# A change to a kernel

A Trainium2 kernel in Tile. Each change is traced through the code before it is run; then its result is given, and at the end why.

## The inputs

From the reference program:

~~~python
D_MODEL = 1024
BATCH = 1
SEQ = 512
DEPTH = 1
MEM_LEN = 256
HEAD_DIM = 64
CONV_CH = D_MODEL // 4
ATTN_HEADS = (3 * D_MODEL // 4) // HEAD_DIM
ATTN_WIDTH = ATTN_HEADS * HEAD_DIM
MIX_WIDTH = CONV_CH + ATTN_WIDTH
IN_WIDTH = 2 * CONV_CH + 3 * ATTN_WIDTH
CONV_KERNEL = 31
DILATED_BRANCHES = ((128, 1), (512, 4), (2048, 16))
ROPE_THETA = 10000.0
MEM_HEADS = 4
MEM_HEAD_DIM = D_MODEL // MEM_HEADS
N_GROUPS = 4
EXPERTS_PER_GROUP = 8
N_EXPERTS = N_GROUPS * EXPERTS_PER_GROUP
TOP_K = 2
EXPERT_FF = D_MODEL // 2
DISPATCH_BLOCK = 256
NORM_EPS = 1e-6
LN_EPS = 1e-5
kernel_name = 'hybrid_conv_dilated_attn_hmoe_encoder'
_drawn_inputs = setup_inputs
def setup_inputs(seed: int = 0) -> dict:
    key = jax.random.key(seed)
    ks = jax.random.split(key, 26)
    f32 = jnp.float32
    D = D_MODEL
    def nrm(k, shape, scale):
        return jax.random.normal(k, shape, f32) * scale
    def gain(k, shape):
        return 1.0 + 0.02 * jax.random.normal(k, shape, f32)
    return {
        'x': jax.random.normal(ks[0], (BATCH, SEQ, D), f32),
        'mem': jax.random.normal(ks[1], (BATCH, MEM_LEN, D), f32),
        'positions': jnp.arange(SEQ, dtype=jnp.int32),
        'mix_norm_g': gain(ks[2], (DEPTH, D)),
        'w_in': nrm(ks[3], (DEPTH, D, IN_WIDTH), D ** -0.5),
        'conv_dw_w': nrm(ks[4], (DEPTH, CONV_KERNEL, CONV_CH), CONV_KERNEL ** -0.5),
        'conv_dw_b': nrm(ks[5], (DEPTH, CONV_CH), 0.02),
        'conv_ln_g': gain(ks[6], (DEPTH, CONV_CH)),
        'conv_ln_b': nrm(ks[7], (DEPTH, CONV_CH), 0.02),
        'conv_out_g': gain(ks[8], (DEPTH, CONV_CH)),
        'attn_out_g': gain(ks[9], (DEPTH, ATTN_WIDTH)),
        'w_out': nrm(ks[10], (DEPTH, MIX_WIDTH, D), MIX_WIDTH ** -0.5),
        'xattn_norm_g': gain(ks[11], (DEPTH, D)),
        'mem_norm_g': gain(ks[12], (DEPTH, D)),
        'w_xq': nrm(ks[13], (DEPTH, D, D), D ** -0.5),
        'w_xk': nrm(ks[14], (DEPTH, D, D), D ** -0.5),
        'w_xv': nrm(ks[15], (DEPTH, D, D), D ** -0.5),
        'w_xo': nrm(ks[16], (DEPTH, D, D), D ** -0.5),
        'moe_norm_g': gain(ks[17], (DEPTH, D)),
        'w_group': nrm(ks[18], (DEPTH, D, N_GROUPS), D ** -0.5),
        'b_group': nrm(ks[19], (DEPTH, N_GROUPS), 0.01),
        'w_router': nrm(ks[20], (DEPTH, D, N_EXPERTS), D ** -0.5),
        'b_router': nrm(ks[21], (DEPTH, N_EXPERTS), 0.01),
        'w1': nrm(ks[22], (DEPTH, N_EXPERTS, D, EXPERT_FF), D ** -0.5),
        'w3': nrm(ks[23], (DEPTH, N_EXPERTS, D, EXPERT_FF), D ** -0.5),
        'w2': nrm(ks[24], (DEPTH, N_EXPERTS, EXPERT_FF, D), EXPERT_FF ** -0.5),
        'final_norm_g': gain(ks[25], (D,)),
    }
def setup_inputs(seed=0):
    import zlib
    import numpy as np
    out = dict(_drawn_inputs(seed))
    spreads = {}
    factors = {'conv_ln_g': 3.106,
     'conv_ln_b': 4.205,
     'conv_out_g': 3.412,
     'attn_out_g': 2.676,
     'xattn_norm_g': 8.0,
     'mem_norm_g': 7.333,
     'b_group': 28.408,
     'b_router': 46.112,
     'final_norm_g': 7.909,
     'moe_norm_g': 8.0}
    for name, (base, spread) in spreads.items():
        noise = np.random.default_rng([zlib.crc32(name.encode()), seed]).standard_normal(out[name].shape)
        drawn = base * np.exp(spread * noise) if base else spread * noise
        out[name] = __import__('jax').numpy.asarray(drawn.astype(out[name].dtype))
    for name, factor in factors.items():
        out[name] = (out[name] * factor).astype(out[name].dtype)
    return out
~~~

## The kernel

This version passes the check below. Parts that the changes do not touch are left out, as marked.

~~~python
from contextlib import ExitStack, contextmanager, nullcontext
import numpy as np
import concourse.bass as bass
import concourse.tile as tile
from concourse import mybir
F32 = mybir.dt.float32
F32R = mybir.dt.float32r
I32 = mybir.dt.int32
BF = mybir.dt.bfloat16
AF = mybir.ActivationFunctionType
ALU = mybir.AluOpType
AX = mybir.AxisListType
PSUM = bass.MemoryType.PSUM
S = 512
D = 1024
NT = S // 128
DC = D // 128
# ... lines 18 to 23 left out
NE = 32
NG = 4
FF = 512
CAP = 64
# ... lines 28 to 30 left out
V_XA, V_MEM, V_MOE, V_DW, V_DB, V_LG, V_LB, V_CO, V_AO, V_FN, V_MIX, V_N = 0, 8, 16, 24, 86, 88, 90, 92, 94, 100, 108, 116
# ... lines 32 to 48 left out
    for _ in range(5):
# ... lines 50 to 54 left out
def rows(ap, n):
    return bass.AP(tensor=ap.tensor, offset=ap.offset, ap=[[0, 128], [1, n]])
def rows2(ap):
    return bass.AP(tensor=ap.tensor, offset=ap.offset, ap=[[2, 128], [256, 4], [1, 2]])
def swapped(c):
    return c & 4 | (c & 1) << 1 | c >> 1 & 1
class K:
# ... lines 62 to 67 left out
        if self.dbg is not None and name in self.dbg:
            self.nc.sync.dma_start(self.dbg[name], ap)
    def ps(self, tag, shape=(128, 512), dt=F32):
        return self.psum.tile(list(shape), dt, tag=tag, name=f"ps_{tag}", bufs=self.PSB[tag])
    def copy(self, out, in_):
        self.flip ^= 1
        if self.flip:
            self.nc.scalar.activation(out, in_, AF.Copy)
        else:
            self.nc.vector.tensor_copy(out, in_)
# ... lines 78 to 93 left out
    def queued(self):
# ... lines 95 to 97 left out
        last = {}
        E = mybir.EngineType
        for i in traced[n:]:
            if i.engine in (E.PE, E.Activation, E.DVE, E.Pool) and not isinstance(i, mybir.InstDMACopy):
                if i.engine in last:
                    self.tc.add_manual_dep(i, last[i.engine].name, mybir.DependencyInfo(
                        mybir.DependencyClass.NoSync, mybir.DependencyReason.DATA), reason="queued")
                last[i.engine] = i
    def mm(self, *args, **kw):
        ins = self.nc.tensor.matmul(*args, **kw)
        return self.tc.keep_in_program_order(ins) if self.ordered else ins
# ... lines 109 to 111 left out
    def mm3(self, out, lhs, rhs, first, last):
        mm = self.mm
        (lh, ll), (rh, rl) = lhs, rhs
        mm(out, lh, rh, start=first, stop=False)
        mm(out, lh, rl, start=False, stop=False)
        mm(out, ll, rh, start=False, stop=last)
# ... lines 118 to 128 left out
            hi = pool.tile([128, 4, 256], F32R, name="whi", tag="whi")
            lo = pool.tile([128, 4, 256], F32R, name="wlo", tag="wlo")
# ... lines 131 to 151 left out
    def setup(self, ctx):
        nc, tc, a = self.nc, self.tc, self.a
        self.PSB = {"pj": 2, "tr": 2, "s": 2, "o": 1, "m": 1}
        self.psum = ctx.enter_context(tc.tile_pool(name="psum", bufs=1, space=PSUM))
        cp = self.cp = ctx.enter_context(tc.tile_pool(name="consts", bufs=1))
# ... lines 157 to 162 left out
        self.inv, self.ident, self.slot = early[:, 0:32], early[:, 32:160], early[:, C_SLOT - C_INV:C_W - C_INV]
        self.ones = cp.tile([128, 128], F32, name="ones")
        self.mhalf = cp.tile([128, 8], F32, name="mhalf")
        self.VT = cp.tile([128, V_N], F32, name="vt")
# ... lines 167 to 215 left out
    def begin(self):
# ... lines 217 to 232 left out
        self.hT = (hi, lo)
# ... lines 234 to 243 left out
        def part(ps, g, c):
            p = ps[c % 4][:, (c // 4) * 256:(c // 4) * 256 + 256]
            sl = slice(g * 256, g * 256 + 256)
            self.split(p, hi[:, c, sl], lo[:, c, sl], scale=self.VT[:, V_MIX + c:V_MIX + c + 1])
        def products(g, out, k, which):
            for i in range(2):
                (lh, ll), (rh, rl) = self.tok(self.hT, k, 2 * g + i), w(k)
# ... lines 251 to 255 left out
        with self.queued():
            p = self.ps("pj")
            for i in range(WARM):
                nc.tensor.matmul(p, warm, warm[:].unsqueeze(1).to_broadcast([128, 4, 128]), start=True, stop=True)
            ps = [self.ps(tag) for tag in ("tr", "s", "tr", "s")]
            out = [self.ps("pj") for _ in range(2)]
# ... lines 262 to 274 left out
            ps = [self.ps(tag) for tag in ("o", "m", "tr", "s")]
            out += [self.ps(tag) for tag in ("tr", "s")]
# ... lines 277 to 304 left out
    def tok(self, T, k, t):
        sl = slice(t * 128, t * 128 + 128)
        hi, lo = T
        return hi[:, k, sl], (lo[k // 4][:, k % 4, sl] if isinstance(lo, list) else lo[:, k, sl])
    def conv_products(self):
# ... lines 310 to 316 left out
        for t in range(NT):
            dg = self.at.tile([128, 128], F32, name="dg", tag="ru")
            nc.vector.tensor_scalar(dg, self.ident, self.rs0[:, t:t + 1], 0.5, op0=ALU.mult, op1=ALU.mult)
            nc.tensor.matmul(p[:, t * 128:t * 128 + 128], self.ones, dg, start=True, stop=True)
# ... lines 321 to 323 left out
        for m in range(2):
            p = self.ps("pj")
            for k in range(DC):
                self.mm3(p, wg(k, m * 128, m * 128 + 128), (self.hT[0][:, k, :], self.hT[1][:, k, :]), k == 0, k == DC - 1)
# ... lines 328 to 331 left out
        for m in range(2):
            p = self.ps("pj")
            for k in range(DC):
                self.mm3(p, wa(k, m * 128, m * 128 + 128), (self.hT[0][:, k, :], self.hT[1][:, k, :]), k == 0, k == DC - 1)
            nc.vector.tensor_tensor(self.cpad[:, m, 15:15 + S], p, sg[:, m, :], op=ALU.mult)
    def conv_depthwise(self):
        nc = self.nc
        self.cacc = self.cv.tile([128, 2, S], F32, name="sg")
        w = lambda k, m: self.VT[:, V_DW + 2 * k + m:V_DW + 2 * k + m + 1]
        b = lambda m: self.VT[:, V_DB + m:V_DB + m + 1]
# ... lines 342 to 361 left out
    def conv_finish(self):
# ... lines 363 to 365 left out
        for t in range(NT):
            p = self.ps("m")
            for m in range(2):
                nc.tensor.transpose(p[:, m * 128:m * 128 + 128], self.cacc[:, m, t * 128:t * 128 + 128], self.ident)
# ... lines 370 to 378 left out
        for m in range(2):
            p = self.ps("m")
            for t in range(NT):
                nc.tensor.transpose(p[:, t * 128:t * 128 + 128], z[t][:, m * 128:m * 128 + 128], self.ident)
            nc.vector.tensor_scalar(zz2[:, m, :], p, self.VT[:, V_LG + m:V_LG + m + 1], self.VT[:, V_LB + m:V_LB + m + 1],
                                    op0=ALU.mult, op1=ALU.add)
        for m in range(2):
# ... lines 386 to 388 left out
            self.split(zz2[:, m, :], hi[:, m, :], lo[:, m, :], scale=self.VT[:, V_CO + m:V_CO + m + 1])
# ... lines 390 to 400 left out
    def project_pair(self, j):
        w = self.pair_weights(j)
        out = []
        for t in range(NT):
            p = self.ps("pj")
            for k in range(DC):
                self.mm3(p[:, 0:256], self.tok(self.hT, k, t), w(k), k == 0, k == DC - 1)
            out.append(self.rotated(p, t))
        return out
    def rotated(self, p, t):
# ... lines 411 to 414 left out
        cos = self.cs[:, t, :].unsqueeze(1).to_broadcast([128, 8, 32])
        sin = self.sn[:, t, :].unsqueeze(1).to_broadcast([128, 8, 32])
# ... lines 417 to 423 left out
    def project_v(self, g, w=None):
        w = w or self.v_weights(g)
        out = []
        for t in range(NT):
            p = self.ps("pj")
            for k in range(DC):
                self.mm3(p[:, 0:256], self.tok(self.hT, k, t), w(k), k == 0, k == DC - 1)
            v = self.at.tile([128, 256], F32, name="v", bufs=8)
            self.nc.scalar.activation(v, p[:, 0:256], AF.Copy, scale=self.rs0[:, t:t + 1])
            out.append(v)
        return out
    def pair_operands(self, qr):
        nc = self.nc
        own = (slice(0, 64), slice(64, 128))
# ... lines 438 to 440 left out
        for src, hi in ((0, qs), (2, ks)):
            p = self.ps("tr")
            for t in range(NT):
                nc.tensor.transpose(p[:, t * 128:t * 128 + 128], qr[t][:, src:src + 2, :].rearrange("p x f -> p (x f)"),
                                    self.ident)
            for i in range(2):
                a, b = own[i], own[1 - i]
                nc.scalar.activation(hi[i][a, :], p[a, :], AF.Copy)
                if src == 0:
                    nc.vector.tensor_tensor(hi[i][b, :], p[a, :], hi[i][a, :].bitcast(F32), op=ALU.subtract)
                else:
                    nc.scalar.activation(hi[i][b, :], p[a, :], AF.Copy)
                    nc.vector.tensor_tensor(kl[i][a, :], p[a, :], hi[i][a, :].bitcast(F32), op=ALU.subtract)
        return [(qs[i], ks[i], kl[i]) for i in range(2)]
    def low_keys(self):
# ... lines 456 to 458 left out
        for i in range(2):
            b = slice(64 - 64 * i, 128 - 64 * i)
# ... lines 461 to 483 left out
    def head_transposed(self, ws):
        pt = []
        for t in range(NT):
            p2 = self.ps("tr")
            for kt in range(NT):
                self.nc.tensor.transpose(p2[:, kt * 128:kt * 128 + 128], ws[t][:, kt * 128:kt * 128 + 128], self.ident)
            if t % 2 == 0:
                pt.append(self.at.tile([128, NT, 256], F32, name="pt", bufs=4))
            self.copy(pt[-1][:, :, (t % 2) * 128:(t % 2) * 128 + 128], p2.rearrange("p (a b) -> p a b", a=NT))
        return pt
    def attend_out(self, j, pts, v):
# ... lines 495 to 503 left out
        self.split(o, self.aT[0][:, 2 + j, :], self.aT[1][:, 2 + j, :], scale=self.VT[:, V_AO + j:V_AO + j + 1])
# ... lines 505 to 513 left out
    def column_sums(self, src, name):
        p = self.ps("m")
        for t in range(NT):
            self.nc.tensor.matmul(p[:, t:t + 1], src[:, t * 128:t * 128 + 128], self.ones[:, 0:1], start=True, stop=True)
# ... lines 518 to 520 left out
    def mem_transposed(self):
        nc = self.nc
        m = [self.wst.tile([128, D], F32, name="mem", tag="wst") for _ in range(2)]
# ... lines 524 to 530 left out
        self.rsqrt(rs, ss, 1.0 / D, 1e-6)
        for t in range(2):
            nc.scalar.activation(m[t], m[t], AF.Copy, scale=rs[:, t:t + 1])
        for c in range(DC):
            p = self.ps("m")
            for t in range(2):
                nc.tensor.transpose(p[:, t * 128:t * 128 + 128], m[t][:, c * 128:c * 128 + 128], self.ident)
            self.split(p[:, 0:ML], T[:, 0, c, :], T[:, 1, c, :], scale=self.VT[:, V_MEM + c:V_MEM + c + 1])
        self.memT = T
    def mem_keys(self):
        T = self.memT
        self.KT = self.act.tile([128, 2, DC, ML], F32R, name="KmT", tag="act")
        for u in range(4):
            w = self.wunit([(self.a["w_xk"][0], u * 256, 256)])
            for m in range(2):
                p = self.ps("pj")
# ... lines 547 to 549 left out
    def mem_values(self, u):
        T = self.memT
        if u == 0:
            self.Vm = self.act.tile([128, 2, 2, D], F32R, name="Vm", tag="act")
        w = self.wunit([(self.a["w_xv"][0], u * 256, 256)])
        for t in range(2):
            p = self.ps("pj")
# ... lines 557 to 560 left out
    def mix_unit(self, u, w, t, at={}):
        nc = self.nc
        p = self.ps(("pj", "s")[t % 2])
# ... lines 564 to 569 left out
    def cross_unit(self, u, w, t, at={}):
        p = self.ps(("pj", "s")[t % 2])
# ... lines 572 to 577 left out
    def residual(self, name, unit, tiles, pool, before=None):
# ... lines 579 to 587 left out
        tiles(lambda u, t, at={}: unit(u, w[u - 2], t, at), drop)
    def half_transposed(self, t, b, tag, between=None):
        p = self.ps(tag)
        for c in range(4):
            if c == 2 and between:
                between()
# ... lines 594 to 599 left out
    def mix_out(self, pool):
# ... lines 601 to 603 left out
        lo = [self.xk.tile([128, 4, S], F32R, name="h2T_lo", tag="x8", bufs=4) for _ in range(2)]
        ss = self.sf.tile([128, NT, 2], F32, name="ss2", bufs=1)
        def half_done(t, b):
            p = self.half_transposed(t, b, "tr")
            sl = slice(t * 128, t * 128 + 128)
            self.split(p, hi[:, b * 4:b * 4 + 4, sl], lo[b][:, :, sl])
# ... lines 610 to 623 left out
        self.rsqrt(self.rs2, self.rs2, 1.0 / D, 1e-6)
# ... lines 625 to 628 left out
    def cross_queries(self, h):
# ... lines 630 to 633 left out
        ps = [self.ps(tag) for tag in (("o", "m") if h == 0 else ("pj", "pj"))]
        n = 2 if h == 0 else 1
        for i in range(n):
            sl = slice(i * S // n, (i + 1) * S // n)
            for m in range(2):
                for k in range(DC):
                    self.mm3(ps[m][:, sl], w(k, m * 128, m * 128 + 128),
                             (self.h2T[0][:, k, sl], self.h2T[1][k // 4][:, k % 4, sl]), k == 0, k == DC - 1)
# ... lines 642 to 644 left out
    def cross_softmax(self, h):
        nc = self.nc
        pw = []
        for t in range(NT):
            p = self.ps("s")
            for c in range(2):
                cc = 2 * h + c
                q, sl = self.qT[h // 2], slice(t * 128, t * 128 + 128)
                qq = (q[:, 0, cc % 4, sl], q[:, 1, cc % 4, sl])
# ... lines 654 to 666 left out
    def cross_turned(self, pw):
        nc = self.nc
        pts = []
        for kt in range(2):
            p = self.ps("tr")
            for t in range(NT):
                nc.tensor.transpose(p[:, t * 128:t * 128 + 128], pw[t][:, kt * 128:kt * 128 + 128], self.ident)
# ... lines 674 to 678 left out
    def cross_values(self, h, pts):
        if h == 0:
            self.oT = [self.xk.tile([128, 2, DC, 128], F32R, name="oT", tag="x8", bufs=4) for _ in range(NT)]
# ... lines 682 to 690 left out
    def cross_out(self, loads):
# ... lines 692 to 696 left out
        self.G = self.xm.tile([128, NT, NE], F32, name="G")
        self.M = self.xm.tile([128, NT, NE], BF, name="M")
        self.RK = self.xm.tile([128, NT, NE], F32, name="RK")
        lgs = self.rt.tile([128, NT, 36], F32, name="lg", bufs=1)
        hTs, logits, ranks = {}, {}, {}
        def turned(t, b, between=None):
            p = self.half_transposed(t, b, "tr", between)
            hTs[t, b] = hT = self.rh.tile([128, 4, 128], F32, name="hmT")
            copied = nc.scalar.activation(hT, p, AF.Copy)
            with self.behind(copied):
                self.half_squares(self.rw, t, b, ss)
        def routed(t, b):
            hT = hTs.pop((t, b))
            if b == 0:
                logits[t] = self.ps(("m", "o")[t % 2])
            for k in range(4):
                self.mm(logits[t][:, 0:36], hT[:, k, :], self.wr[:, b * 4 + k, :], start=b == 0 and k == 0,
                        stop=b == 1 and k == 3)
            if b == 1:
                self.oT[t] = None
                self.hm.append(self.xk.tile([128, 2, D], F32R, name="hm", tag="x8", bufs=4))
                ranks[t] = self.route_tile(t, logits.pop(t), ss, rs, lgs)
        def tiles(unit, drop):
            do = lambda f, *args: (lambda: f(*args))
            rank = lambda t: ranks[t]()
            with self.in_order():
# ... lines 723 to 736 left out
                add, self.gathered = self.first_gather()
# ... lines 738 to 750 left out
    def route_tile(self, t, p, ss, rs, lgs):
# ... lines 752 to 757 left out
        self.rsqrt(r, r, 1.0 / D, 1e-6)
        lg = lgs[:, t, :]
        V.scalar_tensor_tensor(lg, p[:, 0:36], r, self.br, op0=ALU.mult, op1=ALU.add)
        rev = self.C[:, C_REV - C_LT:C_REV - C_LT + NE]
        gl, el = lg[:, 0:NG], lg[:, NG:NG + NE]
        def keys(v, m, n, name):
            k, key = one(name + "k"), row(name + "key", n)
            V.scalar_tensor_tensor(key, v, m, rev[:, 0:n], op0=ALU.is_equal, op1=ALU.mult)
# ... lines 766 to 774 left out
        em = row("em", NE)
        by_group = lambda v: v.rearrange("p (g e) -> p g e", g=NG)
        masked(by_group(em), by_group(el), pen[:].unsqueeze(2).to_broadcast([128, NG, NE // NG]), m1)
        key1, k1 = keys(em, m1, NE, "a")
        no1 = row("no1", NE)
        V.tensor_scalar(no1, key1, k1, -2.0 * BIG, op0=ALU.is_equal, op1=ALU.mult)
        masked(em, em, no1, m2)
        key2, k2 = keys(em, m2, NE, "b")
        oh2 = row("oh2", NE)
        V.tensor_scalar(oh2, key2, k2, None, op0=ALU.is_equal)
        M = self.M[:, t, :]
        V.scalar_tensor_tensor(M, no1, 0.0, oh2, op0=ALU.is_lt, op1=ALU.add)
        with self.tc.high_priority(offset=-60 if t < NT - 1 else 0):
            h = self.xacc[:, t, :]
            for b in range(2):
                c = slice(b * 512, b * 512 + 512)
# ... lines 791 to 795 left out
                else:
                    hn = self.rh.tile([128, 512], F32, name="hn", tag="hmT")
                    nc.scalar.activation(parts(hn[:]), turned, AF.Copy, scale=r)
# ... lines 799 to 813 left out
        def rank():
            p = self.ps(("m", "o")[t % 2])
            for t0 in range(t):
                self.mm(p[:, 0:NE], self.onesb, self.M[:, t0, :], start=t0 == 0, stop=False)
            self.mm(p[:, 0:NE], self.LTb, M, start=t == 0, stop=True)
            V.scalar_tensor_tensor(self.RK[:, t, :], p[:, 0:NE], 1.0, M, op0=ALU.add, op1=ALU.mult)
        return rank
    def counts(self):
        nc = self.nc
        p = self.ps("o")
        for t in range(NT):
            nc.tensor.matmul(p[:, 0:NE], self.onesb, self.M[:, t, :], start=t == 0, stop=t == NT - 1)
        cm = self.xm.tile([128, 1], F32, name="cm")
        nc.vector.tensor_reduce(cm, p[:, 0:NE], AX.X, ALU.max)
# ... lines 828 to 831 left out
    def load(self, count=1):
        for _ in range(count):
            n = self.loaded
            while n in FIRST:
                n += 1
            if n >= len(PIECES):
                return
            self.loaded = n + 1
            left = len(PIECES) - n
            if left > 4:
                self.fetch(n, self.region(n))
            elif left == 1:
                for j in range(2):
                    for k in range(4):
                        c0 = 512 + j * 256
                        w = self.a["w2"][0, NE - 2:NE, k * 128:k * 128 + 128, c0:c0 + 256]
                        self.nc.sync.dma_start(self.last_piece(j, k), w.rearrange("e p f -> p e f"))
    def fetch(self, n, to):
        pr, kind, k, e = PIECES[n]
        if e is None:
            w = self.a["w2"][0, 2 * pr:2 * pr + 2, k * 128:k * 128 + 128, 0:512].rearrange("e p f -> p e f")
            self.nc.sync.dma_start(to, w)
            return
        w = self.a[("w1", "w3", "w2")[kind]][0, 2 * pr + e]
        if kind < 2:
# ... lines 857 to 860 left out
    def load_first(self, i):
        n = FIRST[i]
        self.first[n] = to = self.wsp.tile([128, 2, 512], F32, name="first", tag=("whi", "wlo")[i > 1])
        self.fetch(n, to[:])
    def region(self, n):
        return self.ring[(n - sum(f < n for f in FIRST)) % len(self.ring)]
    def piece(self, *which):
        n = PIECES.index(which)
        return self.first.pop(n)[:] if n in FIRST else self.region(n)
    def last_piece(self, j, k):
        r = self.region(len(PIECES) - 4 + 2 * j + k // 2)
        return r[:, k % 2, :].rearrange("p (e f) -> p e f", e=2)
    def hot(self, oh, d, t):
        self.nc.vector.tensor_tensor(oh[:, t, :].rearrange("p (e s) -> p e s", s=CAP),
                                     self.iota[:].unsqueeze(1).to_broadcast([128, 4, CAP]),
                                     self.RK[:, t, 4 * d:4 * d + 4].unsqueeze(2).to_broadcast([128, 4, CAP]), op=ALU.is_equal)
    def take(self, p, oh, cc, t, start, stop):
        for i in range(2):
            self.mm(p[:, cc % 2 * 256:cc % 2 * 256 + 256], self.hm[t][:, i, cc * 128:cc * 128 + 128], oh[:, t, :],
                    start=start and i == 0, stop=stop and i == 1)
    def put(self, xT, p, cc):
        g = self.gmo[:, swapped(cc):swapped(cc) + 1]
        src = p[:, cc % 2 * 256:cc % 2 * 256 + 256]
        if cc // 2 % 2:
            self.nc.scalar.activation(xT[cc // 4][:, cc % 4, :], src, AF.Copy, scale=g)
        else:
            self.nc.vector.tensor_scalar(xT[cc // 4][:, cc % 4, :], src, g, None, op0=ALU.mult)
    def slots(self):
        return (self.mr.tile([128, NT, 4 * CAP], F32R, name="onehot", bufs=1),
                lambda: [self.wsp.tile([128, 4, 4 * CAP], F32, name="xT", tag="whi") for _ in range(2)])
    def first_gather(self):
        oh, xT = self.slots()
        ps = [self.ps(tag) for tag in ("tr", "s", "s", "tr")]
        def add(t, chunks=range(DC)):
            if chunks[0] == 0:
                self.hot(oh, 0, t)
            for cc in chunks:
                self.take(ps[cc // 2], oh, cc, t, t == 0 and cc % 2 == 0, t == NT - 1 and cc % 2 == 1)
        def end():
            x = xT()
            put = lambda chunks: [self.put(x, ps[cc // 2], cc) for cc in chunks]
            def rest():
                add(NT - 1, range(DC // 2, DC))
                put(range(DC // 2, DC))
# ... lines 905 to 912 stand in the diff
                    self.take(p, oh, cc, t, t == 0, t == NT - 1)
            for cc in (2 * b, 2 * b + 1):
                self.put(xT, p, cc)
    def by_expert(self):
        nc = self.nc
        p = self.ps("m")
        for t in range(NT):
            self.turn(p[0:NE, t * 128:t * 128 + 128], self.RK[:, t, :])
        self.RT = self.mx.tile([128, S], BF, name="rkT")
        nc.gpsimd.memset(self.RT, 0.0)
        nc.vector.tensor_copy(self.RT[0:NE, :], p[0:NE, :])
        self.idb = self.mx.tile([128, NE], BF, name="idb")
        nc.vector.tensor_copy(self.idb, self.ident[:, 0:NE])
        self.Ghl = self.mx.tile([128, NT, NE // 4, 2, 4], F32R, name="ghl")
        for t in range(NT):
            G = self.G[:, t, :].rearrange("p (d e) -> p d e", e=4)
            self.split(G, self.Ghl[:, t, :, 0, :], self.Ghl[:, t, :, 1, :])
    def slot_gates(self, d, oh):
        gt = self.sm.tile([128, 2], F32, name="gt", bufs=2)
        for j in range(2):
            p = self.ps(("o", "m")[j])
            for t in range(NT):
                self.mm(p[:, 0:8], oh[:, t, j * 128:j * 128 + 128], self.Ghl[:, t, d].rearrange("p i e -> p (i e)"),
                        start=t == 0, stop=t == NT - 1)
            for i in range(2):
                q, e = slice(i * 64, i * 64 + 64), 2 * j + i
# ... lines 939 to 988 stand in the diff
                for i in range(2):
                    self.mm(ps[h][i * 64:i * 64 + 64, :], hT[:, k, i * 64:i * 64 + 64], w[i][:, h, :],
                            start=k == 0, stop=k == 3)
            self.load(2)
        out = []
        for h in range(2):
            ys = self.wsp.tile([128, 2, 512], F32R, name="ys", tag="wlo")
            self.gated(ys, ps[h], gt, 512)
            out.append(ys)
        return out
    def gated(self, ys, p, gt, n, before=None):
        nc = self.nc
        nc.scalar.activation(ys[:, 0, 0:n], p[:, 0:n], AF.Copy, scale=gt)
        if before:
            before()
        nc.vector.scalar_tensor_tensor(ys[:, 1, 0:n], p[:, 0:n], gt, ys[:, 0, 0:n].bitcast(F32), op0=ALU.mult,
                                       op1=ALU.subtract)
    def outputs(self, w, hT, gt, n, ys, before=None):
        p = self.ps("s")
        for k in range(4):
            for i in range(2):
                self.mm(p[i * 64:i * 64 + 64, 0:n], hT[:, k, i * 64:i * 64 + 64], w(i, k),
# ... lines 1011 to 1016 stand in the diff
            then(t)
    def scatter_tile(self, t, parts, c0, n, tags):
        ops = [(ct, ys[:, i, 0:n]) for ct, ys in parts for i in range(2)]
        p = self.ps(tags[t % len(tags)])
        for j, (ct, y) in enumerate(ops):
            self.mm(p[:, 0:n], ct[:, t * 128:t * 128 + 128], y, start=j == 0, stop=j == len(ops) - 1)
# ... lines 1023 to 1065 stand in the diff
            w = ((lambda e, k: self.piece(pr, 2, k, None)[:, e, :]) if j == 0 else
                 (lambda e, k: self.last_piece(j - 1, k)[:, e, :]))
            ys = self.outputs(w, hT, gt, c1 - c0, y2[j % 2], before)
            return [(ct, ys)], c0, c1 - c0, ("o", "m", "tr", "tr")
        steps = {0: [(0, 0)], 1: [(1, 0)], 2: [(0, 1), (2, 0), (1, 1)],
# ... lines 1071 to 1076 stand in the diff
        with self.queued():
            last = out(2, lambda: self.scatter_tile(0, *todo))
            for t in range(1, NT):
                self.scatter_tile(t, *todo)
            self.finish_part(0, 0, 512, [NT - 1])
            self.finish_part(1, 512, 768, range(NT))
# ... lines 1083 to 1100 stand in the diff
        nc = self.nc
        for t in tiles:
            x = self.xacc[:, t, c0:c1]
            nc.scalar.activation(self.fj[:, 0:c1 - c0], x, AF.Square, scale=1.0 / 32.0,
                                 accum_out=self.fss[:, t, j:j + 1])
            if j == 0:
                nc.gpsimd.tensor_tensor(self.fo[t][:, 0:512], x, self.fg[:, 0:512], op=ALU.mult)
    def finish_step(self, step, t):
        nc = self.nc
        x, r, s2 = self.xacc[:, t, 768:D], self.frs[:, t:t + 1], self.fss[:, t, 2:3]
        if step == 0:
            nc.vector.tensor_tensor_reduce(self.fk[:, 0:256], x, x, 1.0 / D, 1e-6, ALU.mult, ALU.add, s2)
        elif step == 1:
            nc.vector.tensor_scalar(r, s2, self.fss[:, t, 0:1], self.fss[:, t, 1:2], op0=ALU.add, op1=ALU.add)
            nc.gpsimd.tensor_tensor(r, r, self.mhalf[:, 0:1], op=ALU.pow)
        else:
            fo = self.fo[t]
            nc.scalar.activation(fo[:, 0:512], fo[:, 0:512], AF.Copy, scale=r)
            nc.vector.scalar_tensor_tensor(fo[:, 512:D], self.xacc[:, t, 512:D], r, self.fg[:, 512:D],
                                           op0=ALU.mult, op1=ALU.mult)
            nc.sync.dma_start(self.a["out"][0, t * 128:t * 128 + 128, :], fo)
    def overflow(self, pool):
        nc, tc, a = self.nc, self.tc, self.a
        go = pool.tile([128, NT, NE], F32, name="go")
        hT = self.act.tile([128, DC, S], F32, name="ohT", tag="act")
        for t in range(NT):
            nc.vector.scalar_tensor_tensor(go[:, t, :], self.RK[:, t, :], CAP + 0.5, self.G[:, t, :],
                                           op0=ALU.is_ge, op1=ALU.mult)
            h = pool.tile([128, D], F32, name="oh")
            nc.vector.tensor_tensor(h, self.hm[t][:, 0, :].bitcast(F32), self.hm[t][:, 1, :].bitcast(F32), op=ALU.add)
            for b in range(2):
                p = self.ps("tr")
                for c in range(4):
                    cc = b * 4 + c
                    nc.tensor.transpose(p[:, c * 128:c * 128 + 128], h[:, cc * 128:cc * 128 + 128], self.ident)
                for c in range(4):
                    cc = swapped(b * 4 + c)
                    nc.vector.tensor_scalar(hT[:, cc, t * 128:t * 128 + 128], p[:, c * 128:c * 128 + 128],
                                            self.gmo[:, cc:cc + 1], None, op0=ALU.mult)
        with tc.For_i(0, NE, 1) as e:
            w1 = self.act.tile([128, DC, FF], F32, name="ow1", tag="act")
            w3 = self.act.tile([128, DC, FF], F32, name="ow3", tag="act")
            w2 = pool.tile([128, FF // 128, D], F32, name="ow2")
# ... lines 1144 to 1152 left out
            for f in range(FF // 128):
                ps = []
                for w, tag in ((w1, "pj"), (w3, "s")):
                    p = self.ps(tag)
                    for k in range(DC):
                        nc.tensor.matmul(p, w[:, k, f * 128:f * 128 + 128], hT[:, k, :], start=k == 0, stop=k == DC - 1)
                    ps.append(p)
                nc.scalar.activation(sT[:, f, :], ps[0], AF.Silu)
                nc.vector.tensor_tensor(sT[:, f, :], sT[:, f, :], ps[1], op=ALU.mult)
            for t in range(NT):
                for nh in range(2):
                    p = self.ps("pj")
# ... lines 1165 to 1169 left out
    def finish(self, pool):
        nc = self.nc
        fg = pool.tile([128, D], F32, name="ofg")
        nc.sync.dma_start(fg, rows(self.a["final_norm_g"], D))
        for t in range(NT):
            o = pool.tile([128, D], F32, name="fo", bufs=1)
            ss = self.sm.tile([128, 1], F32, name="nss", bufs=2)
            rs = self.sm.tile([128, 1], F32, name="nrs", bufs=2)
            nc.scalar.activation(o, self.xacc[:, t, :], AF.Square, accum_out=ss)
            self.rsqrt(rs, ss, 1.0 / D, 1e-6)
            nc.vector.scalar_tensor_tensor(o, self.xacc[:, t, :], rs, fg, op0=ALU.mult, op1=ALU.mult)
            nc.sync.dma_start(self.a["out"][0, t * 128:t * 128 + 128, :], o)
    def run(self, ctx):
        nc, tc, a = self.nc, self.tc, self.a
        self.sm = ctx.enter_context(tc.tile_pool(name="small", bufs=2))
# ... lines 1185 to 1187 left out
        self.wsp = sctx.enter_context(tc.tile_pool(name="wsp", bufs=4))
# ... lines 1189 to 1191 left out
        with tc.tile_pool(name="conv", bufs=1, side="right") as self.cv, \
                tc.tile_pool(name="att", bufs=2, side="right") as self.at:
# ... lines 1194 to 1196 left out
            nc.gpsimd.memset(self.ones, 1.0)
# ... lines 1198 to 1242 left out
        self.xacc = xm.tile([128, NT, D], F32, name="xacc")
        with tc.tile_pool(name="w2", bufs=2, side="right") as w2:
            self.mix_out(w2)
        self.qT = {}
        with tc.tile_pool(name="xp", bufs=2, side="right") as self.xp:
# ... lines 1248 to 1263 left out
        region = lambda pool, n, tag=None: pool.tile([128, n, 2, 512], F32, name="ring", tag=tag or "ring")
# ... lines 1265 to 1268 left out
        self.rh = rctx.enter_context(tc.tile_pool(name="rows", bufs=2, side="right"))
# ... lines 1270 to 1273 left out
        nc.sync.dma_start(self.wr[:, :, NG:NG + NE], a["w_router"][0].rearrange("(k p) e -> p k e", p=128))
        nc.sync.dma_start(self.br[:, 0:NG], rows(a["b_group"], NG))
        nc.sync.dma_start(self.br[:, NG:NG + NE], rows(a["b_router"], NE))
        nc.gpsimd.tensor_tensor(self.wr, self.wr, self.VT[:, V_MOE:V_MOE + 8].unsqueeze(2).to_broadcast([128, DC, 36]),
# ... lines 1278 to 1280 left out
        self.iota = xm.tile([128, CAP], F32, name="iota")
        nc.sync.dma_start(self.iota, a["const"][:, C_IOTA:C_IOTA + CAP])
        self.onesb = xm.tile([128, 128], BF, name="onesb")
        nc.gpsimd.memset(self.onesb, 1.0)
        self.LTb = rt.tile([128, 128], BF, name="ltb", bufs=1)
        nc.gpsimd.tensor_copy(self.LTb, self.C[:, 0:128])
        self.ring, self.loaded, self.first, self.halves = [], 0, {}, {}
        for pool, n, tag in ((r1, RING1, None),) + ((self.act, 4, "act"),) * 5:
            self.add_regions(region(pool, n, tag))
        for i in range(len(self.ring)):
            self.load()
        def loads(i):
            if i == 0:
                for _ in range(3):
                    self.add_regions(region(self.wst, 1, "wst"))
                    self.load()
            else:
                for k in ((0, 1, 2, 3), (4, 5))[i - 1]:
                    self.load_first(k)
        self.cross_out(loads)
        rctx.close()
        wctx.close()
        self.mx = mctx.enter_context(tc.tile_pool(name="mx", bufs=1))
        for i in range(RING2):
            r2 = mctx.enter_context(tc.tile_pool(name=f"ring2_{i}", bufs=1))
            self.add_regions(region(r2, 1))
            self.load()
        oh, xT, rest = self.gathered()
        self.counts()
        count = nc.values_load(self.cnt[0:1, 0:1], min_val=0, max_val=S)
        self.by_expert()
        self.experts(oh, xT, rest)
        del oh, xT, rest
        self.sl = self.eT = None
        self.ring = self.fo = self.fg = self.fj = self.fk = None
        mctx.close()
        sctx.close()
        with tc.If(count > CAP):
            with tc.tile_pool(name="over", bufs=1) as pool:
                self.overflow(pool)
                self.finish(pool)
# ... lines 1322 to 1333 stand in the diff
NAMES = ["x", "mem", "positions", "mix_norm_g", "w_in", "conv_dw_w", "conv_dw_b", "conv_ln_g", "conv_ln_b",
         "conv_out_g", "attn_out_g", "w_out", "xattn_norm_g", "mem_norm_g", "w_xq", "w_xk", "w_xv", "w_xo",
         "moe_norm_g", "w_group", "b_group", "w_router", "b_router", "w1", "w3", "w2", "final_norm_g"]
def build(tc, a, dbg=None):
    with ExitStack() as ctx:
        k = K(tc, a, dbg)
        k.setup(ctx)
        k.run(ctx)
        k.dump("VT", k.VT[:])
        k.dump("cs", k.cs[:])
        k.dump("sn", k.sn[:])
HAS_OUT = True
def kernel(**inputs):
    import concourse.bacc as bacc
    from concourse.bass_utils import run_bass_kernel_spmd
    nc = bacc.Bacc("TRN2", target_bir_lowering=False, num_devices=1)
    arrays, a = {}, {}
    for name in NAMES + ["const"]:
        v = constants() if name == "const" else np.ascontiguousarray(inputs[name])
        arrays[f"in_{name}_dram"] = v
        a[name] = nc.dram_tensor(f"in_{name}_dram", v.shape, mybir.dt.from_np(v.dtype), kind="ExternalInput").ap()
    a["out"] = nc.dram_tensor("out_0_dram", (1, S, D), F32, kind="ExternalOutput").ap()
    with tile.TileContext(nc, schedule_with_timeline_sim=True) as tc:
# ... lines 1357 to 1359 left out
~~~

## The check

Each version is built for the chip and then run in the instruction-level simulator with its race detector on. The run must end, and the outputs must be finite and agree with the reference within bounds. A version can fail by a data race, a semaphore race, a deadlock, NaN or inf, wrong values, a read of memory that it has not written, or a refusal by the build. The simulator fills memory that was never written with NaN and refuses most reads of bytes that still belong to an earlier tile. Tile gives a tile its slot at its first write; tiles of one tag take their slots in the order in which the code first writes them, while other ready work may be reordered; a deadlock over slots is found when the kernel is built. The race detector takes semaphore waits and drains, with what follows from them, as order. Queue order serves between TensorE's matmuls and transposes, except in the row-tile case below; on another engine it does not order a compute instruction's write after an earlier compute instruction's read, whatever the distance. It also counts as data races, when nothing orders them, two engines on one PSUM bank and 32-partition quadrant, reads included; two matmuls from different row tiles of one tiling mode into one bank and quadrant; and two Pool instructions in which different Q7 cores both read or both write the same 16 partitions, the cores being counted from each operand's start partition. A wait on an engine's compute instruction covers its earlier compute instructions. Most reads of SBUF or PSUM bytes last written under another tensor's name are refused, padding included.

## Change 1, to the kernel above

~~~diff
--- before.py
+++ after.py
@@ -905,8 +905,8 @@
             put(range(DC // 2))
             return oh, x, rest
         return add, end
-    def gather4(self, d, oh, xT):
-        for b, tag in enumerate(("s", "s", "pj", "pj")):
+    def gather4(self, d, oh, xT, tags):
+        for b, tag in tags:
             p = self.ps(tag)
             for cc in (2 * b, 2 * b + 1):
                 for t in range(NT):
@@ -939,50 +939,55 @@
                 self.nc.scalar.activation(gt[q, j:j + 1], p[q, e:e + 1], AF.Copy)
                 self.nc.vector.tensor_tensor(gt[q, j:j + 1], gt[q, j:j + 1], p[q, 4 + e:5 + e], op=ALU.add)
         return gt
-    def one_hots(self, pr, ct):
+    def ranks_spread(self, pr):
+        p = self.ps("tr")
         for i in range(2):
+            e = 2 * pr + i
+            self.mm(p[i * 64:i * 64 + 64, :], self.idb[:, e:e + 1].to_broadcast([128, 64]), self.RT, start=True, stop=True)
+        return p
+    def one_hots(self, d, tag):
+        ct = self.wsp.tile([128, 2, 512], F32R, name="ct", tag=tag)
+        ps = [self.ranks_spread(2 * d + j) for j in range(2)]
+        for j in range(2):
+            self.nc.vector.tensor_scalar(ct[:, j, :], ps[j], self.slot, None, op0=ALU.is_equal)
+        return ct
+    def experts_up(self, pr, xT, tag, rest=None):
+        nc = self.nc
+        j, s0 = pr % 2, pr % 2 * 128
+        hs = [self.ps(tag) for _ in range(2)]
+        for k2 in range(DC // 2):
+            if rest is not None and k2 == 1:
+                rest()
+            for kind in range(2):
+                w = [self.piece(pr, kind, k2, e) for e in range(2)]
+                for k in (2 * k2, 2 * k2 + 1):
+                    for i in range(2):
+                        self.mm(hs[kind][i * 64:i * 64 + 64, :],
+                                xT[k // 4][:, swapped(k) % 4, s0 + i * 64:s0 + i * 64 + 64], w[i][:, k % 2, :],
+                                start=k == 0, stop=k == DC - 1)
+                self.load(sum(PIECES.index((pr, kind, k2, e)) not in FIRST for e in range(2)))
+                del w
+        if j == 0:
+            self.sl = self.wsp.tile([128, 2, 512], F32, name="sl", tag="whi")
+        sl = self.sl[:, j, :]
+        nc.scalar.activation(sl, hs[0], AF.Silu)
+        nc.vector.tensor_tensor(sl, sl, hs[1], op=ALU.mult)
+    def hidden_turned(self, pairs):
+        for pr in pairs:
+            j, d = pr % 2, pr // 2
+            if j == 0:
+                self.eT[d % 2] = self.wsp.tile([128, 2, 512], F32, name="eT", tag=("whi", "wlo")[d % 2])
             p = self.ps("tr")
-            e = 2 * pr + i
-            self.mm(p, self.idb[:, e:e + 1].to_broadcast([128, 128]), self.RT, start=True, stop=True)
-            q = slice(i * 64, i * 64 + 64)
-            self.nc.vector.tensor_scalar(ct[q, :], p[q, :], self.slot[q, :], None, op0=ALU.is_equal)
-    def experts_up(self, d, xT, rest=None):
-        nc = self.nc
-        for j in range(2):
-            pr, s0 = 2 * d + j, j * 128
-            hs = [self.ps(("pj", "s")[j]) for _ in range(2)]
-            for k2 in range(DC // 2):
-                if rest is not None and j == 0 and k2 == 1:
-                    rest()
-                for kind in range(2):
-                    w = [self.piece(pr, kind, k2, e) for e in range(2)]
-                    for k in (2 * k2, 2 * k2 + 1):
-                        for i in range(2):
-                            self.mm(hs[kind][i * 64:i * 64 + 64, :],
-                                    xT[k // 4][:, swapped(k) % 4, s0 + i * 64:s0 + i * 64 + 64], w[i][:, k % 2, :],
-                                    start=k == 0, stop=k == DC - 1)
-                    self.load(sum(PIECES.index((pr, kind, k2, e)) not in FIRST for e in range(2)))
-                    del w
-            if j == 0:
-                self.sl = self.wsp.tile([128, 2, 512], F32, name="sl", tag="whi")
-            sl = self.sl[:, j, :]
-            nc.scalar.activation(sl, hs[0], AF.Silu)
-            nc.vector.tensor_tensor(sl, sl, hs[1], op=ALU.mult)
-    def hidden_turned(self):
-        if self.eT is None:
-            self.eT = self.wsp.tile([128, 2, 512], F32, name="eT", tag="whi")
-        for j in range(2):
-            p = self.ps("pj")
             for c in range(4):
                 self.turn(p[:, c * 128:c * 128 + 128], self.sl[:, j, c * 128:c * 128 + 128])
-            self.copy(self.eT[:, j, :], p)
-        self.sl = None
-    def hidden(self, j):
-        return self.eT[:, j, :].rearrange("p (a b) -> p a b", a=4)
+            self.copy(self.eT[d % 2][:, j, :], p)
+            if j == 1:
+                self.sl = None
+    def hidden(self, pr):
+        return self.eT[pr // 2 % 2][:, pr % 2, :].rearrange("p (a b) -> p a b", a=4)
     def experts_down(self, pr, gt):
-        j = pr % 2
-        hT = self.hidden(j)
-        ps = [self.ps(tag) for tag in (("tr", "tr"), ("o", "m"))[j]]
+        hT = self.hidden(pr)
+        ps = [self.ps(tag) for tag in ("o", "m")]
         for k in range(4):
             w = [self.piece(pr, 2, k, e) for e in range(2)]
             for h in range(2):
@@ -1011,6 +1016,9 @@
                         start=k == 0, stop=k == 3)
         self.gated(ys, p, gt, n, before)
         return ys
+    def scatter_pair(self, ct, ys, tags):
+        for i in range(2 * NT):
+            self.scatter_tile(i % NT, [(ct, ys[i // NT])], i // NT * 512, 512, tags[i:i + 1])
     def scatter(self, parts, c0, n, tags, then=lambda t: None):
         for t in range(NT):
             self.scatter_tile(t, parts, c0, n, tags)
@@ -1023,43 +1031,53 @@
         xs = self.xacc[:, t, c0:c0 + n]
         self.nc.vector.tensor_tensor(xs, xs, p[:, 0:n], op=ALU.add)
     def experts(self, oh, xT, rest):
-        self.sl = self.eT = None
+        self.sl, self.eT = None, [None, None]
+        near, far = ("s", "s", "pj", "pj", "tr", "tr", "s", "s"), ("s", "s", "tr", "tr", "o", "m", "s", "s")
+        end = ("pj", "pj", "tr", "tr", "o", "m", "pj", "pj")
         with self.in_order():
-            gt, ys = None, []
-            for d in range(NE // 4):
-                self.experts_up(d, xT, rest if d == 0 else None)
-                last = d == NE // 4 - 1
+            gt = None
+            for d in range(NE // 4 - 1):
+                self.experts_up(2 * d, xT, "pj", rest if d == 0 else None)
+                self.experts_up(2 * d + 1, xT, "s")
                 if d == 0:
                     now = self.slot_gates(0, oh)
+                for t in range(NT):
+                    self.hot(oh, d + 1, t)
                 if d:
-                    ys = [self.experts_down(2 * d - 2 + j, gt[:, j:j + 1]) for j in range(2)]
-                gt = now
-                self.hidden_turned()
-                if not last:
-                    for t in range(NT):
-                        self.hot(oh, d + 1, t)
-                    self.gather4(d + 1, oh, xT)
+                    ct = self.one_hots(d - 1, "wlo")
+                    ys = self.experts_down(2 * d - 2, gt[:, 0:1])
+                self.gather4(d + 1, oh, xT, ((0, "pj"), (1, "pj")))
+                self.hidden_turned((2 * d, 2 * d + 1))
+                nxt = self.slot_gates(d + 1, oh)
                 if d:
-                    ct = self.wsp.tile([128, 2, 512], F32R, name="ct", tag="whi")
-                    for j in range(2):
-                        self.one_hots(2 * d - 2 + j, ct[:, j, :])
-                if not last:
-                    now = self.slot_gates(d + 1, oh)
+                    self.scatter_pair(ct[:, 0, :], ys, near)
+                    ys = self.experts_down(2 * d - 1, gt[:, 1:2])
+                    self.eT[(d - 1) % 2] = None
+                self.gather4(d + 1, oh, xT, ((2, "pj"), (3, "pj")))
                 if d:
-                    for h in range(2):
-                        self.scatter([(ct[:, j, :], ys[j][h]) for j in range(2)], h * 512, 512, ("tr", "o", "tr", "m"))
+                    self.scatter_pair(ct[:, 1, :], ys, far)
                     ys = ct = None
+                gt, now = now, nxt
+            n = NE // 2 - 4
+            self.experts_up(n + 2, xT, "pj")
+            ct = self.one_hots(n // 2, "wlo")
+            ys = self.experts_down(n, gt[:, 0:1])
+            self.hidden_turned((n + 2,))
+            self.scatter_pair(ct[:, 0, :], ys, near)
+            ys = self.experts_down(n + 1, gt[:, 1:2])
+            self.eT[n // 2 % 2] = None
+            self.experts_up(n + 3, xT, "s")
             xT = None
-            ct = self.wsp.tile([128, 2, 512], F32R, name="ct", tag="whi")
-            for j in range(2):
-                self.one_hots(NE // 2 - 2 + j, ct[:, j, :])
-            y = self.experts_down(NE // 2 - 2, gt[:, 0:1])
-            for h in range(2):
-                self.scatter([(ct[:, 0, :], y[h])], h * 512, 512, ("tr", "o", "tr", "m"))
-        self.experts_last(NE // 2 - 1, self.hidden(1), ct[:, 1, :], gt[:, 1:2])
-    def experts_last(self, pr, hT, ct, gt):
+            self.scatter_pair(ct[:, 1, :], ys, end)
+            ys = ct = None
+            self.hidden_turned((n + 3,))
+            ct = self.one_hots(n // 2 + 1, "whi")
+            ys = self.experts_down(n + 2, now[:, 0:1])
+        self.experts_last(n + 3, self.hidden(n + 3), ct[:, 1, :], now[:, 1:2],
+                          lambda: self.scatter_pair(ct[:, 0, :], ys, end))
+    def experts_last(self, pr, hT, ct, gt, between):
         self.finish_begin()
-        y2 = [self.wsp.tile([128, 2, 512], F32R, name="y2", tag="wlo") for _ in range(2)]
+        y2 = [self.wsp.tile([128, 2, 512], F32R, name="y2", tag="whi") for _ in range(2)]
         groups = [(0, 512), (512, 768), (768, 1024)]
         def out(j, before=None):
             c0, c1 = groups[j]
@@ -1071,6 +1089,7 @@
                  3: [(0, 2), (2, 1), (1, 2), (0, 3), (2, 2), (1, 3), (2, 3)]}
         with self.in_order():
             first = out(0)
+            between()
             todo = out(1)
             self.scatter(*first)
         self.finish_part(0, 0, 512, range(NT - 1))
@@ -1083,18 +1102,11 @@
             self.scatter(*last, lambda t: [self.finish_step(*s) for s in steps.get(t, ())])
     def finish_begin(self):
         nc = self.nc
-        r = [self.region(PIECES.index((NE // 2 - 3, 2, k, e))) for k in range(4) for e in range(2)]
-        flat = [v.rearrange("p a b -> p (a b)") for v in r[0:6]]
-        self.fg, dg, self.fo = flat[0], flat[1], flat[2:6]
+        r = [self.region(PIECES.index((NE // 2 - 1, 0, k, e))) for k in range(4) for e in range(2)]
+        flat = [v.rearrange("p a b -> p (a b)") for v in r[0:5]]
+        self.fg, self.fo = flat[0], flat[1:5]
         self.fj, self.fk = r[6][:, 0, :], r[6][:, 1, :]
-        for i in range(2):
-            p = self.ps("pj")
-            for c in range(4):
-                d = dg[:, i * 512 + c * 128:i * 512 + c * 128 + 128]
-                v = V_FN + i * 4 + c
-                nc.vector.tensor_scalar(d, self.ident, self.VT[:, v:v + 1], None, op0=ALU.mult)
-                nc.tensor.matmul(p[:, c * 128:c * 128 + 128], self.ones, d, start=True, stop=True)
-            nc.scalar.activation(self.fg[:, i * 512:i * 512 + 512], p, AF.Copy)
+        nc.sync.dma_start(self.fg, rows(self.a["final_norm_g"], D))
         self.fss = self.xm.tile([128, NT, 3], F32, name="fss")
         self.frs = self.sm.tile([128, NT], F32, name="frs", bufs=1)
     def finish_part(self, j, c0, c1, tiles):
@@ -1322,12 +1334,13 @@
 WARM = 8
 RING1, RING2 = 4, 2
 FIRST = (15, 28, 29, 30, 31, 32)
-PIECES = []
-for _d in range(NE // 4 + 1):
-    if _d < NE // 4:
-        PIECES += [(2 * _d + j, kind, k, e) for j in range(2) for k in range(4) for kind in range(2) for e in range(2)]
-    if _d > 0:
-        PIECES += [(2 * _d - 2 + j, 2, k, e) for j in range(2) for k in range(4) for e in range(2)]
+UP = lambda pr: [(pr, kind, k, e) for k in range(4) for kind in range(2) for e in range(2)]
+DOWN = lambda pr: [(pr, 2, k, e) for k in range(4) for e in range(2)]
+PIECES = UP(0) + UP(1)
+for _p in range(2, NE // 2 - 2, 2):
+    PIECES += UP(_p) + UP(_p + 1) + DOWN(_p - 2) + DOWN(_p - 1)
+_p = NE // 2 - 4
+PIECES += UP(_p + 2) + DOWN(_p) + DOWN(_p + 1) + UP(_p + 3) + DOWN(_p + 2) + DOWN(_p + 3)
 PIECES[-8:] = [(NE // 2 - 1, 2, k, None) for k in range(8)]
 KDVE = 19
 TA, TB, TC = 2, 5, 6
~~~

### Trace

1. The diff, in order.
 - `gather4` takes (chunk, PSUM tag) pairs from its caller.
 - `one_hots` spreads two experts' ranks into one "tr" bank by two 64-column matmuls. It allocates `ct` itself in "whi" or "wlo".
 - `experts_up` handles one pair, with one PSUM tag for both products.
 - `hidden_turned` writes `eT[d % 2]`, in "whi" or "wlo", through "tr".
 - `experts_down` always uses "o" and "m".
 - `scatter_pair` is new: one pair, eight tiles, one tag each.
 - `experts` is reordered: `slot_gates(d + 1, oh)` now stands between the two downs.
 - `experts_last` gets `between`, and `y2` moves to "whi".
 - `finish_begin` loads `fg` by DMA and takes other ring regions.
 - `PIECES` is reordered.

2. `gather4`. In trip d, `hot(oh, d + 1, t)` runs after the previous trip's second-half gather. Chunks 0 and 1 fill `xT[0]`, chunks 2 and 3 `xT[1]`, both after `experts_up(2 * d + 1)` in the code. The tiles are the same objects, so Tile orders these reads and writes. Nothing is stale here.

3. `ranks_spread`. The outputs are `p[0:64]` and `p[64:128]`, both K=128 with `start=True`. The Trainium skill's PSUM page says the cleared region is the bank times the written quadrants; quadrants 0-1 and 2-3 are disjoint, and each group is a single matmul. Both are column tiles of one full row span, so the row-tile collision does not arise. The vector read takes one PSUM tensor and a `[128, 1]`-style scalar, and writes F32R to SBUF. Two "tr" tiles are live, with two slots. Legal.

4. `scatter_pair`. For i = 0, 4 and 7 the tile is 0, 0 and 3 and the column start is 0, 512 and 512; `tags[i:i + 1]` has length one, so `tags[t % 1]` is valid. All eight (tile, half) parts are added once per pair, and the two pairs of a block add separately. The sum is the same.

5. `PIECES`. Consumption is UP(0), UP(1); then for d = 1 to 6, UP(2d), UP(2d+1), DOWN(2d-2), DOWN(2d-1); then UP(14), DOWN(12), DOWN(13), UP(15), DOWN(14), DOWN(15). The list has that order. `FIRST` index 32 is still (2, 0, 0, 0). That closes the list.

6. "whi" and "wlo", four slots each. Could a slot be wanted while its holder still waits on later code?
 - "whi" in d = 1: `xT` twice, `eT[0]`, `sl`: four.
 - "wlo" in d = 1: `ct`, `ys` twice, `eT[1]`: four. Then `ys = self.experts_down(2 * d - 1, ...)` wants two more while the name `ys` still holds the old pair.
 
 Does the Python name hold the slot? `rest` closes over `ps` from `first_gather`, two "tr" and two "s" tiles, and the caller keeps `rest` through all of `experts`; the passing version reuses those tags inside. So release follows the accessors, and the old `ys` has its last access in the near scatter, before the second down. The two slots come free in time.

7. The gate tiles. The allocation is untouched: `gt = self.sm.tile([128, 2], F32, name="gt", bufs=2)`, two slots. Call the tiles g0, g1 and so on.
 - d = 0: `now = self.slot_gates(0, oh)` gives g0, and `nxt` gives g1. `gt, now = now, nxt` leaves gt = g0, now = g1. Two are live.
 - d = 1: `experts_down(0, gt[:, 0:1])` reads g0. Then `nxt = self.slot_gates(d + 1, oh)` first writes g2. After it, `ys = self.experts_down(2 * d - 1, gt[:, 1:2])` reads g0 again. g1 is read only in d = 2.
 
 At g2's first write g0 and g1 are both unfinished: three tiles, two slots. In the old order both downs stood before `slot_gates(d + 1, oh)`, leaving only g1 and g2.

8. Can the scheduler escape by running down(1) early, so that g0 is released first? The PSUM tags decide.
 - `slot_gates(2)` writes `self.ps("o")` for j = 0, and its readers are the activation and the add into `gt`. They cannot issue without g2's slot, so its "o" tile stays held.
 - PSB gives "o": 1 and "m": 1. `experts_down` takes `ps = [self.ps(tag) for tag in ("o", "m")]`, so down(1) needs the "o" bank that `slot_gates(2)` holds.
 - Tiles of one tag are first written in code order, so down(1)'s "o" tile cannot pass `slot_gates(2)`'s. The near scatter between them uses s, s, pj, pj, tr, tr, s, s and never touches "o".
 
 The cycle: g2's slot waits for g0's release; that waits for the `gated` reads in down(1); those wait for down(1)'s matmuls; those wait for the "o" bank; that waits for the copies into g2. Each link is a stated order or a slot count. No ready work breaks it.

9. A middle trip, d = 3: gt = g2, now = g3, nxt = g4, with `gt[:, 1:2]` read after g4's first write. The same cycle. The trips end at d = 6; the tail calls no `slot_gates`.

10. Remaining places. `experts_last`: "whi" then holds `ct` and two `y2`, while `between` still finds `ys` and `ct` bound, so it reads valid tiles. `finish_begin` now borrows the regions of (15, 0, k, e), indices 352, 353, 356, 357 and 360 for `fg` and `fo`. With the counts shown (4, five times 4, 3, and 2) the ring would be 29 regions, and index 381 of the last w2 pieces would fall on 352's region, which `fg` overwrites. `add_regions` is left out, so this stays a possible wrong value and lies behind any build failure.

11. Weighing. The possible region overlap needs a finished run. The gate-tile cycle is met in trip d = 1 on every schedule: three live `gt` tiles in two slots, with the freeing read behind the one-slot "o" bank. A slot deadlock is found when the kernel is built, so the forecast is a build that stops with a deadlock.

Verdict before the run: it deadlocks (chance of passing: 4 in 100).

### Result

The version deadlocked.

~~~text
DeadlockException: Deadlock detected!
Tile gt_6615 (needed by I-6621, InstActivation from kernel.py::939) is waiting for a slot of tag 'gt' (without tag= or offset=, a tile's tag is its name) of pool 'small' (bufs=2); all of that tag's slots are held by gt_6284, gt_6358.
Tile ps_o_6666 (needed by I-6668, InstMatmult from kernel.py::107) is waiting for a slot of tag 'o' of pool 'psum' (bufs=1); all of that tag's slots are held by ps_o_6616.
If the tiles on a line above must be live at the same time, raise bufs= for their tag or give some of them another tag.
  line 1369, in kernel: with tile.TileContext(nc, schedule_with_timeline_sim=True) as tc:
~~~

## Trying a fix

Steps 7 and 8 found it: gt_6284 and gt_6358 fill both `gt` slots, gt_6615 waits for a third, and ps_o_6616 blocks ps_o_6666. Three gate tiles need three slots. Step 10's likely ring overlap is mended too, by borrowing indices 360 to 364 and 366.

~~~diff
--- before.py
+++ after.py
@@ -929,5 +929,5 @@
             self.split(G, self.Ghl[:, t, :, 0, :], self.Ghl[:, t, :, 1, :])
     def slot_gates(self, d, oh):
-        gt = self.sm.tile([128, 2], F32, name="gt", bufs=2)
+        gt = self.sm.tile([128, 2], F32, name="gt", bufs=3)
         for j in range(2):
             p = self.ps(("o", "m")[j])
@@ -1103,5 +1103,5 @@
     def finish_begin(self):
         nc = self.nc
-        r = [self.region(PIECES.index((NE // 2 - 1, 0, k, e))) for k in range(4) for e in range(2)]
+        r = [self.region(PIECES.index((NE // 2 - 1, kind, k, e))) for k in (2, 3) for kind in range(2) for e in range(2)]
         flat = [v.rearrange("p a b -> p (a b)") for v in r[0:5]]
         self.fg, self.fo = flat[0], flat[1:5]
~~~

At most three gate tiles are live, and the oldest ends with the second down, before the next trip's `slot_gates`. The borrowed indices 360 to 364 and 366 are the ones the passing version used, so they are the same regions, spent in `experts_up(15)` and clear of 376 to 383. The third `gt` slot costs little room, but the SBUF total is not printed, and a race or deadlock behind the first fault could remain. A pass is likely. Chance of passing: 82 in 100.

The patched version passed the check.

The passing run confirms that three `gt` slots remove the deadlock while the moved `slot_gates` call stays; the patched version was not run on a chip. The patch cures the fault and gives up no order, only one small slot of SBUF. The change of regions was not tested alone: its need rests on the left-out `add_regions`, as does the forecast's "clear of 376 to 383". No other printed place needs the same mend.

## Why change 1 failed

The deciding rule comes from the check's description: a tile takes its slot at its first write, and tiles of one tag are first written in code order, so a later read cannot be brought forward to free a `gt` slot when the work that feeds it needs the "o" slot, and the instructions that must release that slot wait for the `gt` slot themselves. Before the change both downs of a trip stood ahead of `slot_gates(d + 1, oh)`, so two slots sufficed.

On a chip. The build stops while the instructions are being ordered, so no program exists and nothing reaches a chip.

The trace in hindsight. The forecast was right, and steps 7 and 8 decided it.

Step 6 infers "release follows the accessors" from the first version's reuse of the tags that `rest` still names. The patched version's pass agrees with it: the second down of a trip gets its "wlo" slots.

Step 10 rests on the left-out `add_regions`. With 29 regions, index 381 shares a region with 352 (`fg`), and 382 shares one with 353 (`fo[0]`), which the step does not mention. The patched version borrows neither, and no run reached the overlap.

To carry over. When a call that allocates a rotating tile is moved ahead of the last read of an older tile of that tag, count the live tiles against `bufs`, and check whether the read that frees one needs, through its own inputs, a slot of any tag that the moved call holds while it waits, or must follow that call by an order that the code keeps.
